# Expert MLP: per-expert counts drive runtime skipping of the third row group in the up and down matmuls

A Trainium2 kernel in Tile, reviewed for correctness before it was run.

## The reference

~~~python
import jax, jax.numpy as jnp
from jax import lax
import numpy as np
D_MODEL = 1024
BATCH = 1
SEQ = 512
DEPTH = 1
DEC_BATCH = 8
DEC_SEQ = 4
PAST_LEN = 256
PAGE_SIZE = 128
D_CONV = 512
CONV_WIDTH = 3
N_HEADS = 8
HEAD_DIM = 64
D_ATTN = N_HEADS * HEAD_DIM
Q_BLOCK = 128
N_GROUPS = 4
EXPERTS_PER_GROUP = 4
N_EXPERTS = N_GROUPS * EXPERTS_PER_GROUP
TOP_K = 2
D_EXPERT = 512
LN_EPS = 1e-5
DEEPNORM_ALPHA = (2 * DEPTH) ** 0.25
DEEPNORM_BETA = (8 * DEPTH) ** -0.25
N_IN = 3 * D_CONV + 3 * D_ATTN + N_HEADS + 2 * D_MODEL
SPLIT_POINTS = (D_CONV, 2 * D_CONV, 3 * D_CONV,
                3 * D_CONV + D_ATTN, 3 * D_CONV + 2 * D_ATTN, 3 * D_CONV + 3 * D_ATTN,
                3 * D_CONV + 3 * D_ATTN + N_HEADS, 3 * D_CONV + 3 * D_ATTN + N_HEADS + D_MODEL)
kernel_name = 'hybrid_conv_fox_hmoe_decode_step'
def layer_norm(x, g, b):
    xf = x.astype(jnp.float32)
    mu = jnp.mean(xf, axis=-1, keepdims=True)
    var = jnp.mean(jnp.square(xf - mu), axis=-1, keepdims=True)
    y = (xf - mu) * lax.rsqrt(var + LN_EPS) * g.astype(jnp.float32) + b.astype(jnp.float32)
    return y.astype(x.dtype)
def short_conv(u_ext, conv_w):
    L = u_ext.shape[1] - (CONV_WIDTH - 1)
    out = conv_w[0] * u_ext[:, 0:L]
    for j in range(1, CONV_WIDTH):
        out = out + conv_w[j] * u_ext[:, j:j + L]
    return out
def fox_attention(q, k, v, logf):
    N, Sq = q.shape[0], q.shape[1]
    Sk = k.shape[1]
    offset = Sk - Sq
    c = jnp.cumsum(logf.astype(jnp.float32), axis=1)
    ck = jnp.transpose(c, (0, 2, 1))
    cq = c[:, offset:]
    kf = k.astype(jnp.float32)
    vf = v.astype(jnp.float32)
    kpos = jnp.arange(Sk)
    qb = min(Q_BLOCK, Sq)
    nb = Sq // qb
    q_blocks = jnp.swapaxes(q.reshape(N, nb, qb, N_HEADS, HEAD_DIM), 0, 1)
    c_blocks = jnp.swapaxes(cq.reshape(N, nb, qb, N_HEADS), 0, 1)
    pos_blocks = (offset + jnp.arange(Sq)).reshape(nb, qb)
    scale = HEAD_DIM ** -0.5
    def block(args):
        qblk, cblk, qpos = args
        s = jnp.einsum('nqhd,nkhd->nhqk', qblk.astype(jnp.float32), kf) * scale
        s = s + jnp.transpose(cblk, (0, 2, 1))[..., None] - ck[:, :, None, :]
        s = jnp.where(kpos[None, :] <= qpos[:, None], s, -1e30)
        p = jax.nn.softmax(s, axis=-1)
        return jnp.einsum('nhqk,nkhd->nqhd', p, vf)
    o = lax.map(block, (q_blocks, c_blocks, pos_blocks))
    return jnp.swapaxes(o, 0, 1).reshape(N, Sq, D_ATTN).astype(q.dtype)
def hier_moe(x, w_group, w_router, w1, w3, w2):
    N, S, D = x.shape
    t = x.reshape(N * S, D)
    gl = (t @ w_group).astype(jnp.float32)
    gp = jax.nn.softmax(gl, axis=-1)
    p_g, g_idx = lax.top_k(gp, 1)
    el = (t @ w_router).astype(jnp.float32).reshape(-1, N_GROUPS, EXPERTS_PER_GROUP)
    el_sel = jnp.take_along_axis(el, g_idx[:, :, None], axis=1)[:, 0]
    ep = jax.nn.softmax(el_sel, axis=-1)
    top_w, top_i = lax.top_k(ep, TOP_K)
    top_w = top_w / jnp.sum(top_w, axis=-1, keepdims=True)
    wts = p_g * top_w
    ids = g_idx * EXPERTS_PER_GROUP + top_i
    gate = jnp.sum(jax.nn.one_hot(ids, N_EXPERTS, dtype=jnp.float32) * wts[..., None], axis=1)
    gate = gate.astype(t.dtype)
    y = jnp.zeros_like(t)
    for e in range(N_EXPERTS):
        h = jax.nn.silu(t @ w1[e]) * (t @ w3[e])
        y = y + gate[:, e:e + 1] * (h @ w2[e])
    return y.reshape(N, S, D)
def layer(x, conv_buf, k_past, v_past, logf_past,
          w_in, b_f, conv_w, w_conv_out, w_attn_out, w_o, ln1_g, ln1_b,
          w_group, w_router, w1, w3, w2, ln2_g, ln2_b):
    N, S, _ = x.shape
    h = x @ w_in
    xc, bg, cg, q, k, v, fg, ga, gb = jnp.split(h, SPLIT_POINTS, axis=-1)
    u = cg * xc
    u_ext = jnp.concatenate([conv_buf.astype(u.dtype), u], axis=1)
    y_a = (bg * short_conv(u_ext, conv_w)) @ w_conv_out
    conv_new = u_ext[:, -(CONV_WIDTH - 1):]
    q = q.reshape(N, S, N_HEADS, HEAD_DIM)
    k = k.reshape(N, S, N_HEADS, HEAD_DIM)
    v = v.reshape(N, S, N_HEADS, HEAD_DIM)
    logf = jax.nn.log_sigmoid(fg.astype(jnp.float32) + b_f.astype(jnp.float32))
    k_all = jnp.concatenate([k_past.astype(k.dtype), k], axis=1)
    v_all = jnp.concatenate([v_past.astype(v.dtype), v], axis=1)
    logf_all = jnp.concatenate([logf_past.astype(jnp.float32), logf], axis=1)
    y_b = fox_attention(q, k_all, v_all, logf_all) @ w_attn_out
    mix = (jax.nn.sigmoid(ga) * y_a + jax.nn.sigmoid(gb) * y_b) @ w_o
    x = layer_norm(DEEPNORM_ALPHA * x + mix, ln1_g, ln1_b)
    x = layer_norm(DEEPNORM_ALPHA * x + hier_moe(x, w_group, w_router, w1, w3, w2), ln2_g, ln2_b)
    return x, k, v, logf, conv_new
def setup_inputs(seed: int = 0) -> dict:
    key = jax.random.key(seed)
    ks = jax.random.split(key, 24)
    n_pages = PAST_LEN // PAGE_SIZE
    n_used = DEC_BATCH * n_pages
    n_pool = n_used + (n_used + 3) // 4
    f32 = jnp.float32
    nrm = lambda k, shape, s: jax.random.normal(k, shape, f32) * s
    page_table = jax.random.permutation(ks[0], n_pool)[:n_used].reshape(DEC_BATCH, n_pages).astype(jnp.int32)
    return {
        'x_prompt': nrm(ks[1], (BATCH, SEQ, D_MODEL), 1.0),
        'x_sample': nrm(ks[2], (DEC_BATCH, DEC_SEQ, D_MODEL), 1.0),
        'cache_k': nrm(ks[3], (DEPTH, n_pool, PAGE_SIZE, N_HEADS, HEAD_DIM), 1.0),
        'cache_v': nrm(ks[4], (DEPTH, n_pool, PAGE_SIZE, N_HEADS, HEAD_DIM), 1.0),
        'cache_logf': jax.nn.log_sigmoid(3.0 + nrm(ks[5], (DEPTH, n_pool, PAGE_SIZE, N_HEADS), 1.0)),
        'state_conv': nrm(ks[6], (DEPTH, DEC_BATCH, CONV_WIDTH - 1, D_CONV), 0.5),
        'page_table': page_table,
        'w_in': nrm(ks[7], (DEPTH, D_MODEL, N_IN), D_MODEL ** -0.5),
        'b_f': 3.0 + nrm(ks[8], (DEPTH, N_HEADS), 0.5),
        'conv_w': nrm(ks[9], (DEPTH, CONV_WIDTH, D_CONV), 0.5),
        'w_conv_out': nrm(ks[10], (DEPTH, D_CONV, D_MODEL), D_CONV ** -0.5),
        'w_attn_out': nrm(ks[11], (DEPTH, D_ATTN, D_MODEL), D_ATTN ** -0.5),
        'w_o': nrm(ks[12], (DEPTH, D_MODEL, D_MODEL), DEEPNORM_BETA * D_MODEL ** -0.5),
        'ln1_g': 1.0 + nrm(ks[13], (DEPTH, D_MODEL), 0.05),
        'ln1_b': nrm(ks[14], (DEPTH, D_MODEL), 0.02),
        'w_group': nrm(ks[15], (DEPTH, D_MODEL, N_GROUPS), D_MODEL ** -0.5),
        'w_router': nrm(ks[16], (DEPTH, D_MODEL, N_EXPERTS), D_MODEL ** -0.5),
        'w1': nrm(ks[17], (DEPTH, N_EXPERTS, D_MODEL, D_EXPERT), D_MODEL ** -0.5),
        'w3': nrm(ks[18], (DEPTH, N_EXPERTS, D_MODEL, D_EXPERT), D_MODEL ** -0.5),
        'w2': nrm(ks[19], (DEPTH, N_EXPERTS, D_EXPERT, D_MODEL), DEEPNORM_BETA * D_EXPERT ** -0.5),
        'ln2_g': 1.0 + nrm(ks[20], (DEPTH, D_MODEL), 0.05),
        'ln2_b': nrm(ks[21], (DEPTH, D_MODEL), 0.02),
    }
def reference(x_prompt, x_sample, cache_k, cache_v, cache_logf, state_conv, page_table,
              w_in, b_f, conv_w, w_conv_out, w_attn_out, w_o, ln1_g, ln1_b,
              w_group, w_router, w1, w3, w2, ln2_g, ln2_b):
    n_pages = page_table.shape[1]
    past_len = n_pages * PAGE_SIZE
    xp, xs = x_prompt, x_sample
    kp_l, vp_l, fp_l, cp_l, ks_l, vs_l, fs_l, cs_l = [], [], [], [], [], [], [], []
    for l in range(DEPTH):
        params = (w_in[l], b_f[l], conv_w[l], w_conv_out[l], w_attn_out[l], w_o[l], ln1_g[l], ln1_b[l],
                  w_group[l], w_router[l], w1[l], w3[l], w2[l], ln2_g[l], ln2_b[l])
        nb = xp.shape[0]
        xp, kp, vp, fp, cp = layer(
            xp, jnp.zeros((nb, CONV_WIDTH - 1, D_CONV), xp.dtype),
            jnp.zeros((nb, 0, N_HEADS, HEAD_DIM), xp.dtype), jnp.zeros((nb, 0, N_HEADS, HEAD_DIM), xp.dtype),
            jnp.zeros((nb, 0, N_HEADS), jnp.float32), *params)
        db = xs.shape[0]
        k_past = cache_k[l][page_table].reshape(db, past_len, N_HEADS, HEAD_DIM)
        v_past = cache_v[l][page_table].reshape(db, past_len, N_HEADS, HEAD_DIM)
        f_past = cache_logf[l][page_table].reshape(db, past_len, N_HEADS)
        xs, ksn, vsn, fsn, csn = layer(xs, state_conv[l], k_past, v_past, f_past, *params)
        kp_l.append(kp); vp_l.append(vp); fp_l.append(fp); cp_l.append(cp)
        ks_l.append(ksn); vs_l.append(vsn); fs_l.append(fsn); cs_l.append(csn)
    return (xp, xs,
            jnp.stack(kp_l), jnp.stack(vp_l), jnp.stack(fp_l), jnp.stack(cp_l),
            jnp.stack(ks_l), jnp.stack(vs_l), jnp.stack(fs_l), jnp.stack(cs_l))
_drawn_inputs = setup_inputs
def setup_inputs(seed=0):
    import zlib
    import numpy as np
    out = dict(_drawn_inputs(seed))
    spreads = {}
    factors = {'cache_logf': 4.753, 'ln2_b': 2.755}
    for name, (base, spread) in spreads.items():
        noise = np.random.default_rng([zlib.crc32(name.encode()), seed]).standard_normal(out[name].shape)
        drawn = base * np.exp(spread * noise) if base else spread * noise
        out[name] = __import__('jax').numpy.asarray(drawn.astype(out[name].dtype))
    for name, factor in factors.items():
        out[name] = (out[name] * factor).astype(out[name].dtype)
    return out
~~~

## The kernel before

This version passed the check below.

Parts that the change does not touch are left out, as marked.

~~~python
from contextlib import ExitStack
import concourse.bass as bass
import concourse.tile as tile
from concourse import mybir
from concourse._compat import with_exitstack
from concourse.masks import make_identity
import concourse._compat as _compat
def _quiet(msg, *args, **kwargs):
    kwargs.pop("level", None)
_compat.warn_once_per_call_stack = _quiet
_compat.log.warn_once_per_call_stack = _quiet
F32 = mybir.dt.float32
F32R = mybir.dt.float32r
BF = mybir.dt.bfloat16
F16 = mybir.dt.float16
I32 = mybir.dt.int32
AF = mybir.ActivationFunctionType
ALU = mybir.AluOpType
AX = mybir.AxisListType.X
PSUM = bass.MemoryType.PSUM
D = 1024
NPR = 512
NSM = 32
T = NPR + NSM
HT = T // 2
NT = 5
NH = 8
HD = 64
PG = 128
NE = 16
NG = 4
EG = 4
NR = NG + NE
DE = 512
EPS = 1e-5
ALPHA = 2.0 ** 0.25
CAP = 96
BIG = 1.0e30
FAR = 1024.0
NRB = 2
NPRE = 6
UN0 = 2
SB = 3
NE0 = 2
TAIL = """add20 add01 mean0- add11 add21 mean1- mean2- square0- inverse0- square1- square2- gain1- copy30 inverse1- gain2-
# ... lines 46 to 48 left out
WB = 4
KC = 2
ORDER = (4, 0, 1, 2, 3)
RING = ["pre"] * NPRE + ["rawb"] * NRB + ["raw"] * 2 + ["whl"] * 4 + ["half"] * 6
LAG = 2
MID = 4
FIRST = (1, 2, 3, 0, 4)
WARM = 8
DIRECT = (0, 2)
LNP = (1, 3)
ZJOB = 2
WK = (6, 4, 7, 5, 3, 16, 3)
XF = 3
VCUT = (0, 2, 5, 8)
RV = (0,)
QK0 = 5
QK1 = 4
XW = 3
CW = 3
X1Q = "gggaa"
ZPE = (3, 4)
AHEAD = 5
THR0 = 20
YB = 2
NXG = 3
VW = 260
LATE = (20, 21)
ACTQ = (19,)
C_XC, C_BG, C_CG, C_Q, C_K, C_V, C_FG, C_GA, C_GB = 0, 512, 1024, 1536, 2048, 2560, 3072, 3080, 4104
@with_exitstack
def layer_kernel(ctx: ExitStack, tc: tile.TileContext, i_, o_):
# ... lines 80 to 114 left out
    const = ctx.enter_context(tc.tile_pool(name="const", bufs=1))
    base_p = ctx.enter_context(tc.tile_pool(name="basep", bufs=1))
    psum = ctx.enter_context(tc.tile_pool(name="psum", bufs=1, space=PSUM))
    ph1 = ExitStack()
    p1 = ph1.enter_context(tc.tile_pool(name="p1", bufs=1))
    pha = ExitStack()
    pa = pha.enter_context(tc.tile_pool(name="pa", bufs=1, side="right"))
    def half(name, shape, dt=F32):
        return base_p.tile(shape, dt, name=name, tag="half", bufs=6)
    def halves_of(name, shape, dt=F32):
        return [half(f"{name}{a}", shape, dt) for a in range(2)]
    def ps_mm(name):
        return psum.tile([128, 2, 512], F32, name=name, tag="mm", bufs=2)
    def ps_s(name):
        return psum.tile([128, 512], F32, name=name, tag="s", bufs=2)
    def ps_t(name):
        return psum.tile([128, 4, 128], F32, name=name, tag="t", bufs=1)
    def ps_o(name):
        return psum.tile([128, 4, 128], F32, name=name, tag="o", bufs=1)
    def ps_4(name):
        return ps_s(name).rearrange("p (a b) -> p a b", a=4)
    def split(src, shape, name, eng=None, rnd=None):
        both = base_p.tile([128, 2] + shape[1:], F32R, name=name + "s", tag="whl", bufs=WB)
# ... lines 138 to 148 left out
    onesb = const.tile([128, 128], BF, name="onesb")
# ... lines 150 to 154 left out
    ident = const.tile([128, 128], F32, name="ident")
    make_identity(nc, ident)
    def f8(name, dt=F32, shape=None):
        return p1.tile(shape or [128, 4, T], dt, name=name, tag="f8", bufs=5)
    def raw_tile(name, w=256):
        return base_p.tile([128, 8, w], F32, name=name, tag="raw", bufs=2)
# ... lines 161 to 178 left out
    bfb = pa.tile([128, NH], F32, name="bfb")
    nc.gpsimd.dma_start(bfb, i_["b_f"].to_broadcast([128, NH]))
    cw = p1.tile([128, 3, 4], F32, name="cw")
    nc.gpsimd.dma_start(cw, i_["conv_w"].rearrange("l j (f p) -> p (l j) f", p=128),
                        allow_slow_non_contiguous=True)
    st_sb = p1.tile([16, 512], F32, name="st_sb", tag="stsb")
    nc.gpsimd.dma_start(st_sb, st_rows)
    ptb = pa.tile([128, 16], I32, name="ptb")
    nc.gpsimd.dma_start(ptb, ptab.rearrange("n j -> (n j)").unsqueeze(0).to_broadcast([128, 16]))
    pt16 = pa.tile([16, 1], I32, name="pt16")
    for j in range(2):
        nc.gpsimd.dma_start(pt16[8 * j:8 * j + 8, :], ptab[:, j:j + 1])
    wrr = const.tile([128, 8, NR], F32, name="wrr")
    nc.gpsimd.dma_start(wrr[:, :, :NG], w_g)
    nc.gpsimd.dma_start(wrr[:, :, NG:], w_r)
    gb = const.tile([128, 2, 8], F32, name="gb")
# ... lines 195 to 212 left out
    smp = pa.tile([128, 8, NSM], F32, name="smp")
    sel = const.tile([128, NSM], F32, name="sel")
# ... lines 215 to 225 left out
    v = pa.tile([128, NT, 512], F32, name="v")
    zf = pa.tile([128, NT, NH], F32, name="zf")
# ... lines 228 to 230 left out
    for un in range(2):
# ... lines 232 to 243 left out
        for t in (range(NT) if un == 0 else (4, 0, 1, 2, 3)):
# ... lines 245 to 260 left out
            else:
                part = pa.tile([128, VW], F32, name="vpart", tag="at_t", bufs=2)
# ... lines 263 to 271 left out
    lft = pa.tile([128, NT, NH], F32, name="lft")
    def fs(name):
        return pa.tile([128, NT * NH], F32, name=name)
# ... lines 275 to 279 left out
    wtab = const.tile([128, 1], F32, name="wtab")
# ... lines 281 to 292 left out
    identb = const.tile([128, 128], BF, name="identb")
    nc.vector.tensor_copy(identb, ident)
    ones = pa.tile([128, 288], F32, name="ones")
    nc.gpsimd.memset(ones, 1.0)
    upto = pa.tile([128, 128], F32, name="upto")
    nc.gpsimd.affine_select(upto, ones[:, :128], pattern=[[1, 128]], compare_op=ALU.is_ge, fill=0.0,
                            base=0, channel_multiplier=-1)
    upto4 = pa.tile([NSM, NSM], F32, name="upto4")
# ... lines 301 to 303 left out
    cmask = pa.tile([128, 128], BF, name="cmask")
# ... lines 305 to 307 left out
    later = pa.tile([128, 128], F32, name="later")
    nc.gpsimd.affine_select(later, ones[:, :128], pattern=[[-1, 128]], compare_op=ALU.is_gt, fill=0.0,
                            base=0, channel_multiplier=1)
    before = const.tile([128, 128], BF, name="before")
    nc.gpsimd.affine_select(before, ones[:, :128], pattern=[[1, 128]], compare_op=ALU.is_gt, fill=0.0,
                            base=0, channel_multiplier=-1)
    rsel = pa.tile([NH, 4, NH, 4], F32, name="rsel")
# ... lines 315 to 317 left out
    prow = const.tile([128, 1], I32, name="prow")
    nc.gpsimd.iota(prow, pattern=[[0, 1]], base=0, channel_multiplier=1)
    pcol = const.tile([128, 1], F32, name="pcol")
    nc.vector.tensor_copy(pcol, prow)
    slot = const.tile([128, CAP], BF, name="slot")
    nc.gpsimd.iota(slot, pattern=[[1, CAP]], base=1, channel_multiplier=0,
                   allow_small_or_imprecise_dtypes=True)
    rn = pa.tile([128, 2], F32, name="rn")
    rni = pa.tile([128, 2], I32, name="rni")
# ... lines 327 to 329 left out
    coln = p1.tile([128, 2, 8, 4], F32, name="coln", tag="trc", bufs=2)
# ... lines 331 to 334 left out
    smask = pa.tile([128, 2, 32], BF, name="smask")
    for g in range(2):
        a = p1.tile([128, 32], F32, name="sma", tag="tra", bufs=2)
        b = p1.tile([128, 32], F32, name="smb", tag="trb", bufs=2)
# ... lines 339 to 344 left out
    pgi = pa.tile([128, 16], I32, name="pgi")
# ... lines 346 to 381 left out
    stT = p1.tile([128, 4, 16], F32, name="stT")
    ych, ycl = f8("ych", F32R), f8("ycl", F32R)
    ctl = p1.tile([128, 4, 2 + 16], F32, name="ctl")
    def conv_steps():
        for un in range(2):
# ... lines 387 to 390 left out
            for c in range(2):
# ... lines 392 to 394 left out
                cg = p1.tile([128, T], F32, name="cg", tag="tra", bufs=2)
# ... lines 396 to 400 left out
                U = p1.tile([128, 2 + NPR + 48], F32, name="U", tag="trb", bufs=2)
# ... lines 402 to 408 left out
                V = p1.tile([128, T], F32, name="V", tag="trc", bufs=2)
# ... lines 410 to 422 left out
            for c in range(2):
# ... lines 424 to 426 left out
                V = vs[c]
# ... lines 428 to 444 left out
    cq = pa.tile([128, 4, NH], F32, name="cq")
    nc.vector.tensor_copy(cq.rearrange("p t h -> p (t h)"), cpv[:, :32])
    esb = pa.tile([NH, NSM], F32, name="esb")
# ... lines 448 to 451 left out
    nege = pa.tile([NH, NSM], F32, name="nege")
# ... lines 453 to 461 left out
    cc = p1.tile([NH, NPR], F32, name="cc", tag="stsb")
# ... lines 463 to 469 left out
    OT = f8("OT")
    ckbs = {}
    qks = {}
    def scores(pr, i):
        if i == 0:
            ckbs[pr] = pa.tile([128, 2, NPR], F32, name="ckb", tag="ckb", bufs=2)
            for hh in range(2):
                nc.gpsimd.dma_start(ckbs[pr][:, hh], cdr[2 * pr + hh:2 * pr + hh + 1, :].to_broadcast([128, NPR]))
        if i == 1:
            both = base_p.tile([128, 2, 2, NPR], F32R, name="qks", tag="whl", bufs=WB)
# ... lines 480 to 485 left out
        nm = pa.tile([128, 3, 2], F32, name="nm", tag="nm", bufs=4)
# ... lines 487 to 500 left out
        for hh in range(2):
            S = Ss[hh]
            h = 2 * pr + hh
            tt = pa.tile([128, 512], F32, name="at_t", tag="at_t", bufs=2)
# ... lines 505 to 507 left out
            pp = pa.tile([128, 512], F32, name="at_p", tag="at_p", bufs=4)
# ... lines 509 to 515 left out
    def weights_t(i, pp):
# ... lines 517 to 520 left out
        pt = pa.tile([128, 2, 512], F32, name="at_pt", tag="at_pt", bufs=2)
# ... lines 522 to 534 left out
    for x, (pr, i) in enumerate(jobs):
        if x == 13:
            lg = pa.tile([16, PG, NH], F32, name="lg", tag="ckb", bufs=2)
            nc.gpsimd.indirect_dma_start(out=lg.rearrange("p a b -> p (a b)"), out_offset=None, in_=cf_rows,
                                         in_offset=bass.IndirectOffsetOnAxis(ap=pt16[:, 0:1], axis=0))
        if x == ZJOB:
            zero = p1.tile([128, 512], F32, name="zero", tag="stsb")
# ... lines 542 to 557 left out
    lt = pa.tile([128, 16, NH], F32, name="lt", tag="lt")
# ... lines 559 to 565 left out
    dd = pa.tile([128, 2, 64], F32, name="dd", tag="dd")
    nc.vector.tensor_copy(dd, dps[:, 0].rearrange("p (a b) -> p a b", a=2))
    for g in range(2):
        tg = NPR + 16 * g
        qbd = pa.tile([128, 4, 4, 32], F32, name="qbd", tag="at_t", bufs=2)
# ... lines 571 to 577 left out
        eqr = pa.tile([NH, 4, NH, 4], F32, name="eqr", tag="eqr")
# ... lines 579 to 582 left out
        dde = pa.tile([128, 2, 32, 4], F32, name="dde", tag="dde")
# ... lines 584 to 586 left out
        S = ps_s("Ss")
# ... lines 588 to 595 left out
        for j in range(2):
            kts = []
            for n in range(4):
# ... lines 599 to 603 left out
                if n % 2 == 0:
                    kts.append(pa.tile([128, 2, 4, 128], F32, name="kt", tag="at_pt", bufs=2))
# ... lines 606 to 612 left out
        nm = pa.tile([128, 3], F32, name="nms", tag="nm", bufs=4)
        nc.vector.tensor_reduce(nm[:, 0:1], S[:, :288], axis=AX, op=ALU.max, negate=True)
        pp = pa.tile([128, 288], F32, name="sp", tag="at_t", bufs=2)
        nc.scalar.activation(pp, S[:, :288], AF.Exp, bias=nm[:, 0:1], accum_out=nm[:, 1:2])
        nc.vector.reciprocal(nm[:, 2:3], nm[:, 1:2])
        if g == 1:
# ... lines 619 to 624 left out
        pt = pa.tile([128, 3, 128], F32, name="spt", tag="at_pt", bufs=2)
# ... lines 626 to 637 left out
        so = pa.tile([128, 512], F32, name="so", tag="at_p", bufs=4)
        nc.vector.tensor_scalar(so, po, nm[:, 2:3], None, op0=ALU.mult)
        run(rest, 1)
        sot = ps_t("sot")
# ... lines 642 to 651 left out
    for t in range(NT):
# ... lines 653 to 656 left out
        ko = pa.tile([128, 4, 128], F32, name="ko", tag="at_p", bufs=4)
# ... lines 658 to 665 left out
    cpo = p1.tile([2, 512], F32, name="cpo", tag="tra", bufs=2)
# ... lines 667 to 671 left out
    cso = p1.tile([16, 512], F32, name="cso", tag="tra", bufs=2)
    nc.vector.tensor_copy(cso, cps[:16].rearrange("p a b -> p (a b)"))
    nc.gpsimd.dma_start(cs_o, cso)
    def raw_4k(src, name, tag="raw"):
        r = base_p.tile([128, 4, 512], F32, name=name, tag=tag, bufs=2)
# ... lines 677 to 679 left out
    pr_p = ctx.enter_context(tc.tile_pool(name="prp", bufs=1, side="right"))
# ... lines 681 to 692 left out
    def raw_load(e, j):
# ... lines 694 to 700 left out
        elif kind == "pre":
            r = pr_p.tile(shape, F32, name=name, tag="pre", bufs=NPRE)
        elif kind == "raw":
            r = base_p.tile(shape, F32, name=name, tag="raw", bufs=2)
        elif kind == "whl":
            r = base_p.tile(shape, F32, name=name, tag="whl", bufs=WB)
        else:
            r = p2.tile(shape, F32, name=name, tag="rawb", bufs=NRB)
        with ExitStack() as st:
            if ring["n"] in LATE:
                st.enter_context(tc.issue_after(first.ins))
# ... lines 712 to 721 left out
        if ring["n"] > THR0:
            for ld in lds:
                tc.add_manual_dep(ld.ins, loads[-1 - AHEAD].ins.name,
                                  mybir.DependencyInfo(mybir.DependencyClass.Sync, mybir.DependencyReason.DATA),
                                  reason="bounded queue of weight loads")
        return r
    units = [(e, j) for e in range(2) for j in range(4)]
    mix = halves_of("mix", [128, 4, T])
    def branch(w_out, c_gate, sh, sl, first):
        late = []
        def output(f, e, wh, wl, c):
            m = mix[f // 4][:, f % 4]
            py = ps_mm("py")
            for hf, cs in halves:
                for k in range(4):
                    mm3(py[:, hf, :HT], wh[:, k, c * 128:(c + 1) * 128], wl[:, k, c * 128:(c + 1) * 128],
                        sh[:, k, cs], sl[:, k, cs], k == 0, k == 3)
            if first:
                nc.vector.tensor_mul(h2(m), h2(e), py[:, :, :HT])
            else:
                nc.vector.tensor_mul(h2(e), h2(e), py[:, :, :HT])
                nc.vector.tensor_add(m, m, e)
        for un in range(4):
# ... lines 745 to 747 left out
            if len(ring["e"]) < NPRE and (un >= UN0 or not first):
                with tc.issue_after(raw_ins[-1].ins):
                    u = units[len(ring["e"])]
                    ring["e"].append((u, raw_load(*u)))
            for c in range(2):
# ... lines 753 to 755 left out
                e = p1.tile([128, T], F32, name="sg", tag=("tra", "trb", "trc")[f % 3], bufs=2)
# ... lines 757 to 779 left out
    p2 = ctx.enter_context(tc.tile_pool(name="p2", bufs=1))
    msm = p2.tile([128, 8, NSM], F32, name="msm", tag="soh", bufs=2)
# ... lines 782 to 785 left out
    for b in range(NXG):
        xgs.append(p2.tile([128, D], F32, name=f"xg{b}"))
# ... lines 788 to 797 left out
    wr3 = p2.tile([128, 2, 8, 32], F32, name="wr3", tag="xgh", bufs=1)
# ... lines 799 to 803 left out
    def small(name, shape, dt=F32):
        return p2.tile([128] + shape, dt, name=name)
# ... lines 806 to 819 left out
    stt = p2.tile([128, NT, 2, 6], F32, name="stt")
    mvs = p2.tile([128, NT, 5], F32, name="mvs")
# ... lines 822 to 830 left out
    warm = p2.tile([128, 1], F32, name="warm")
# ... lines 832 to 839 left out
    lpart = p2.tile([128, NT, 128], F32, name="lpart", tag="xgl", bufs=1)
    for a in (lgt, rank, goh, asb):
        nc.gpsimd.memset(a, 0.0)
    pps = ps_s("pps")
    sums_last = []
    zt_last = {}
    wk = []
    def parts_of(x, n, cm=None):
# ... lines 848 to 855 left out
        zT = p2.tile([128, 4, 128], F32, name="zT", tag=("hh", "hl")[x % 2], bufs=1)
        zt_last[0] = nc.scalar.activation(zT[:, :, :m], pp[:, :, :m], AF.Copy)
        pl = ps_s("pl")
        for k in range(4):
            mm(pl[32 * k:32 * k + 32, :m], wr3[:, 0, 4 * n + k], zT[:, k, :m], start=True, stop=True,
# ... lines 861 to 871 left out
        lg_ = lgt[:m, x]
        nc.vector.scalar_tensor_tensor(lg_, pl[:m, 256:256 + NR], sc[:, 3:4], cm[:m], op0=ALU.mult, op1=ALU.add)
        dv = p2.tile([128, 5, 4, 4], F32, name="dv", tag="dv", bufs=2)
        l5 = lg_.rearrange("p (r j) -> p r j", j=4)
        nc.vector.tensor_sub(dv[:m], l5.unsqueeze(2).to_broadcast([m, 5, 4, 4]),
                             l5.unsqueeze(3).to_broadcast([m, 5, 4, 4]))
        nc.vector.tensor_tensor(dv[:m], dv[:m], thr[:m].unsqueeze(1).to_broadcast([m, 5, 4, 4]), op=ALU.is_gt)
        nc.vector.tensor_reduce(rank[:m, x].rearrange("p (r i) -> p r i", i=4), dv[:m], axis=AX, op=ALU.add)
        nc.vector.tensor_single_scalar(goh[:m, x], rank[:m, x, :NG], 0.0, op=ALU.is_equal)
        nc.vector.scalar_tensor_tensor(asb[:m, x], rank[:m, x, NG:].rearrange("p (g e) -> p g e", g=NG), 1.0,
                                       goh[:m, x].unsqueeze(2).to_broadcast([m, NG, EG]),
                                       op0=ALU.is_le, op1=ALU.mult)
        if x < NT - 1:
            mm(pps[:, (x + 1) * NE:NT * NE],
               onesb, asb[:, x].rearrange("p g e -> p (g e)").unsqueeze(1).to_broadcast([128, NT - 1 - x, NE]),
               start=x == 0, stop=False, skip_group_check=True)
    def ln1_out(x):
# ... lines 889 to 891 left out
        x1 = p2.tile([128, D], F32, name="x1", tag="y", bufs=YB)
# ... lines 893 to 896 left out
        else:
            for a in range(2):
                cs = slice(512 * a, 512 * a + 512)
                with tc.issue_after((cm_last if a else agg_last).ins):
                    nc.vector.scalar_tensor_tensor(x1[:m, cs], res[t][:m, cs], sc[:, 0:1], ln_g[:m, cs],
                                                   op0=ALU.subtract, op1=ALU.mult)
                if a == 0:
                    nc.scalar.activation(x1[:m, cs], x1[:m, cs], AF.Copy, scale=sc[:, 3:4])
                    nc.gpsimd.tensor_add(x1[:m, cs], x1[:m, cs], ln_b[:m, cs])
                else:
                    with tc.issue_after(sums_last[-1].ins):
                        nc.vector.scalar_tensor_tensor(x1[:m, cs], x1[:m, cs], sc[:, 3:4], ln_b[:m, cs],
                                                       op0=ALU.mult, op1=ALU.add)
        q = {"s": nc.sync, "a": nc.scalar, "g": nc.gpsimd}
        rows = slice(t * 128, t * 128 + m)
# ... lines 912 to 921 left out
    for n in range(2):
# ... lines 923 to 928 left out
        for x in (FIRST if n == 0 else range(NT)):
            t = order[x]
            if (n, x) == (0, 3):
                ones2 = p2.tile([128, 128], F32, name="ones2", tag="soh", bufs=2)
                nc.gpsimd.memset(ones2, 1.0)
                wsum = p2.tile([128, 2, 32], F32, name="wsum", tag="dv", bufs=2)
                nc.vector.tensor_reduce(wsum, wr3.rearrange("p a k j -> p a j k"), axis=AX, op=ALU.add)
                pcb = ps_s("pcb")
                mm(pcb[:, :64], ones2, wsum.rearrange("p a j -> p (a j)"), start=True, stop=True)
                nc.vector.tensor_copy(cb.rearrange("p a j -> p (a j)"), pcb[:, :64])
# ... lines 939 to 948 left out
            else:
                part = p2.tile([128, 512], F32, name="opart", tag="su", bufs=1)
                po = sample_rows("pos", msm, lambda k: raw_o[2 * n + k // 4][:, k % 4], 512, part)
            nc.vector.scalar_tensor_tensor(res[t][:m, cs], res[t][:m, cs], ALPHA, po, op0=ALU.mult, op1=ALU.add)
            ln_stats(res[t], m, t, n)
            if n == 1:
                sc, agg_last = ln_scale(m, t)
                cm = p2.tile([128, NR], F32, name="cm", tag="cm", bufs=2)
                nc.vector.scalar_tensor_tensor(sc[:, 4:5], sc[:, 0:1], -1.0, sc[:, 3:4], op0=ALU.mult, op1=ALU.mult)
                cm_last = nc.vector.scalar_tensor_tensor(cm[:m], cb[:m, 0, :NR], sc[:, 4:5], cb[:m, 1, :NR], op0=ALU.mult,
                                               op1=ALU.add)
            if todo:
# ... lines 961 to 964 left out
                    parts_of(x, 1, cm)
                    if x < NT - 1:
                        ln1_out(x)
                todo[-1] = both
    todo.pop()()
    last_x1 = ln1_out(NT - 1)
    flat = "p t e -> p (t e)"
    asf = asb.rearrange("p t g e -> p t (g e)")
    mm(pps[:, :NT * NE], before, asf.rearrange(flat), start=False, stop=True, skip_group_check=True)
    keep_warm(wk[0], WK[3])
    pos = small("pos", [NT, NE], BF)
    nc.vector.scalar_tensor_tensor(pos.rearrange(flat), pps[:, :NT * NE], 1.0, asf.rearrange(flat),
                                   op0=ALU.add, op1=ALU.mult)
    E0 = NE - KC
    yhl, ohT = {}, {}
    gat = small("gat", [NE])
    gat2 = small("gat2", [NE, 2])
    gix = small("gix", [NE], I32)
    onehot = {}
    def onehots(e):
        oh = p2.tile([128, NT, CAP], BF, name="soh", tag="soh", bufs=2)
# ... lines 986 to 989 left out
    def gate_of(e, parts):
        nc.vector.tensor_reduce(gat[:CAP, e:e + 1], parts, axis=AX, op=ALU.add)
        if e < E0:
            nc.scalar.activation(gat2[64:, e, 0:1], gat[:64, e:e + 1], AF.Copy)
            for q in range(4):
# ... lines 995 to 997 left out
    def place(e):
        pmt = ps_s("pmt")
        oh = onehots(e)
        for x in range(NT):
            mm(pmt[:CAP, :5], oh[:, x], mv[:, x, e], start=x == 0, stop=x == NT - 1)
        me = p2.tile([CAP, 1], F32, name="me", tag="me", bufs=2)
# ... lines 1004 to 1010 left out
    def place_early(e):
        oh = onehots(e)
        pm0 = ps_s("pm0")
        for x in range(NT):
            mm(pm0[:CAP, :1], oh[:, x], tokh[:, x:x + 1], start=x == 0, stop=x == NT - 1)
        return to_index(e, pm0[:CAP, :1]), gather(e)
    def gates_early(e):
        oh = onehot[e]
        pg0 = ps_s("pg0")
        for x in range(NT):
            mm(pg0[:CAP, :3], oh[:, x], mv[:, x, e, 2:5], start=x == 0, stop=x == NT - 1)
        gate_of(e, pg0[:CAP, :3])
    gix0, first = place_early(0)
    second = place_early(1)[1]
    keep_warm(wk[0], WK[4])
    gl = lgt[:, :, :NG]
    el = lgt[:, :, NG:]
    oh1 = small("oh1", [NT, NE])
    oh2 = small("oh2", [NT, NE])
    nc.vector.scalar_tensor_tensor(oh1, rank[:, :, NG:], 0.0, asf, op0=ALU.is_equal, op1=ALU.mult)
    nc.vector.tensor_sub(oh2, asf, oh1)
    pick = p2.tile([128, NT, NE], F32, name="pick", tag="dv", bufs=2)
    m1, m2, gm = small("m1", [NT]), small("m2", [NT]), small("gm", [NT])
    nc.vector.tensor_mul(pick, oh1, el)
    nc.vector.tensor_reduce(m1, pick, axis=AX, op=ALU.add)
# ... lines 1036 to 1044 left out
    nc.vector.reciprocal(pg, pg)
    nc.vector.tensor_scalar(pg, pg, 1.0 / ALPHA, None, op0=ALU.mult)
    w2e = small("w2e", [NT])
    nc.vector.tensor_sub(w2e, m2, m1)
# ... lines 1049 to 1057 left out
    gr = p2.tile([128, NT, NE], F32, name="gr", tag="dv", bufs=2)
# ... lines 1059 to 1068 left out
    over = small("over", [NT, NE])
    nc.vector.tensor_scalar(over, pos, float(CAP + 1), None, op0=ALU.is_ge)
    nc.vector.tensor_mul(over, over, gt)
    pmax = small("pmax", [1])
    nc.vector.tensor_reduce(pmax, pos.rearrange(flat), axis=AX, op=ALU.max)
    pmT = ps_s("pmT")
    nc.tensor.transpose(pmT[:1, :128], pmax, ident)
    keep_warm(wk[0], WK[5])
    flag = small("flag", [1])
    nc.vector.tensor_reduce(flag[:1], pmT[:1, :128], axis=AX, op=ALU.max)
    flagi = small("flagi", [1], I32)
    nc.vector.tensor_copy(flagi[:1], flag[:1])
    def rows_by_two(xr):
        return xr.rearrange("c (j p r) -> c j r p", p=128, r=2)
    def x_t(e):
        x = p2.tile([128, 8, CAP], F32, name="xgT", tag=("xgh", "xgl")[e % 2], bufs=1)
# ... lines 1085 to 1100 left out
                nc.scalar.activation(x[:, sl], pp[:, :, :CAP], AF.Copy)
        return x
    def up_round(g, pab, x, raws, ks):
        out = pab.rearrange("p a b -> p (a b)")[:, 256 * g:256 * g + 256].rearrange("p (a b f) -> p a b f", a=2, f=32)
        for k in ks:
            rhs = raws[k // 2][:, :, k % 2].rearrange("p a (b c f) -> p a b c f", c=4, f=32)
            for c in range(4):
                mm(out[32 * c:32 * c + 32], x[:, k, 32 * g:32 * g + 32], rhs[:, :, :, c], start=k == 0 and g != 1,
                   stop=k == 7, skip_group_check=True)
    def up(e, a, pab, x):
        for j in (2 * a, 2 * a + 1):
            raws = {j: raw_e(e, j)}
            for k in (2 * j, 2 * j + 1):
                for g in range(3):
                    up_round(g, pab, x, raws, (k,))
    def glu(pab):
        ab = pab.rearrange("p a b -> p (a b)")[:, :768].rearrange("p (s a c) -> p s a c", s=3, a=2)
        su = p2.tile([128, 3, 128], F32, name="su", tag="su", bufs=1)
        nc.scalar.activation(su, ab[:, :, 0], AF.Silu)
        nc.vector.tensor_mul(su, su, ab[:, :, 1])
        return su
    def h_t(su, tag="hh"):
        h = p2.tile([128, 4, CAP], F32, name="hT", tag=tag, bufs=1)
        h_done.append(nc.vector.transpose(h.rearrange("p b (g s) -> p g b s", g=3),
                                          su.rearrange("p g (b f) -> p g b f", b=4)))
        return h
    h_done = []
    pe_last = []
    def down_round(r, py, h, raws, ks):
        for k in ks:
            for q in range(4):
                g, c = (q % 2, 2 * (q // 2) + r) if r < 2 else (2, q)
                mm(py[32 * q:32 * q + 32, 256 * r:256 * r + 256], h[:, k, 32 * g:32 * g + 32],
                   raws[k // 2][:, k % 2, 256 * c:256 * c + 256], start=k == 0 and r != 1, stop=k == 3,
                   skip_group_check=True)
    def down(e, h):
        y = p2.tile([CAP, D], F32, name="y", tag="y", bufs=YB)
        py = ps_mm("py").rearrange("p a b -> p (a b)")
        for j in range(2):
            raws = {j: raw_e(e, 4 + j)}
            for k in (2 * j, 2 * j + 1):
                for r in range(3):
                    down_round(r, py, h, raws, (k,))
        nc.scalar.activation(y[:64, :512], py[:64, :512], AF.Copy, scale=gat[:64, e:e + 1])
        nc.scalar.activation(y[:64, 512:], py[64:, :512], AF.Copy, scale=gat2[64:, e, 0:1])
        for q in range(4):
            nc.scalar.activation(y[64:, 256 * q:256 * q + 256], py[32 * q:32 * q + 32, 512:768], AF.Copy,
                                 scale=gat2[32 * q:32 * q + 32, e, 1:2])
        nc.gpsimd.indirect_dma_start(out=acc, out_offset=bass.IndirectOffsetOnAxis(ap=gix[:CAP, e:e + 1], axis=0),
                                     in_=y, in_offset=None, bounds_check=T - 1, oob_is_err=False,
                                     compute_op=ALU.add)
    def down_raws(e):
        return [raw_e(e, 4 + j) for j in range(2)]
    def down_mm(py, raws, n, h, ks=range(4)):
        for k in ks:
            pe_last.append(mm(py[:CAP], h[:, k], raws[k // 2][:, k % 2, n * 512:(n + 1) * 512], start=k == 0,
                              stop=k == 3))
    def onehots_t(e):
        if not ohT:
            ohT["all"] = pr_p.tile([CAP, KC, NT, 128], F32R, name="ohT", tag="pre", bufs=NPRE)
        ohp = psum.tile([CAP, NT, 128], BF, name="ohp", tag="o", bufs=1)
        for x in range(NT):
            nc.tensor.transpose(ohp[:, x], onehot[e][:, x], identb)
        ohT[e] = ohT["all"][:, e - E0]
        nc.vector.tensor_copy(ohT[e], ohp)
    def keep_half(e, n, py):
        cs = slice(n * 512, (n + 1) * 512)
        yh, yl = yhl[e][:, 0, cs], yhl[e][:, 1, cs]
        return (nc.scalar.activation(yh, py, AF.Copy, scale=gat[:CAP, e:e + 1]),
                nc.vector.scalar_tensor_tensor(yl, py, gat[:CAP, e:e + 1], yh.bitcast(F32), op0=ALU.mult,
                                               op1=ALU.subtract))
    def down_kept(e, h):
        yhl[e] = p2.tile([CAP, 2, D], F32R, name="yhl", tag="rawb", bufs=NRB)
        raws = down_raws(e)
        for n in range(2):
            py = ps_s("py")
            down_mm(py, raws, n, h)
            keep_half(e, n, py[:CAP])
    nxt = x_t(0)
    keep_warm(wk[0], WK[6])
    su = None
    for e in range(NE):
        pab = ps_mm("pab")
        cur = nxt
        if e == NE - 1:
            ht = h_t(su)
        up(e, 0, pab, cur)
        if e == 0:
            for a in range(2):
# ... lines 1190 to 1197 left out
        if e == NE - 1:
            down_kept(e - 1, ht)
            for a in range(E0, NE - 1):
                onehots_t(a)
        up(e, 1, pab, cur)
        if e + 1 + NXG < NE:
            place(e + 1 + NXG)
            gather(e + 1 + NXG)
        if e == NE - 1:
            su = glu(pab)
            ht2 = h_t(su, "hl")
            with tc.issue_after(h_done[-1].ins):
                onehots_t(e)
        if su is not None and e < NE - 1:
            (down if e - 1 < E0 else down_kept)(e - 1, ht)
        if e < NE - 1:
            su = glu(pab)
        if e == NE // 2:
            top = nc.values_load(flagi[:1, 0:1], min_val=0, max_val=T)
    zt = []
    def z_load(x):
        t = order[x]
        if x % 2 == 0:
            zt.append(pr_p.tile([128, 2, D], F32, name="z", tag="pre", bufs=NPRE))
# ... lines 1222 to 1234 left out
    def z_part(x, e, ns=(0, 1)):
        m = rows_of(order[x])
        for n in ns:
            cs = slice(n * 512, (n + 1) * 512)
            mm(pz[x][n][:m], ohT[e][:, x, :m], yhl[e][:, 1, cs], start=e == E0, stop=False)
            pe_last.append(mm(pz[x][n][:m], ohT[e][:, x, :m], yhl[e][:, 0, cs], start=False,
                              stop=e == NE - 1 and x not in ZPE))
    pz = {}
    def z_bank(x):
        if x == 2:
            pz[x] = [(ps_t, ps_o)[n]("pz2").rearrange("p a b -> p (a b)") for n in range(2)]
        elif x == SB:
            pz[x] = [ps_s("pz3") for n in range(2)]
        else:
            p = ps_mm("pz")
            pz[x] = [p[:, n] for n in range(2)]
        for e in range(E0, NE - 1):
            z_part(x, e)
    for x in range(3):
# ... lines 1254 to 1256 left out
    lw = pr_p.tile([128, 2, D], F32, name="lnw", tag="pre", bufs=NPRE)
# ... lines 1258 to 1264 left out
    junk = p2.tile([128, D], F32, name="junk", tag="y", bufs=YB)
    ws = [p2.tile([128, 8], F32, name=f"ws{t}") for t in range(NT)]
    eps2 = p2.tile([128, 1], F32, name="eps2")
    nc.gpsimd.memset(eps2, EPS / ALPHA ** 2)
    class Rows:
# ... lines 1270 to 1275 left out
        def add(self, n, pz):
            self.keep(nc.vector.scalar_tensor_tensor(self.half(n), self.half(n), 1.0, pz[n][:self.m], op0=ALU.mult,
                                                     op1=ALU.add, accum_out=(self.s, self.s2)[n]))
        def copy(self, n, pz):
            self.keep(nc.scalar.activation(self.half(n), pz[n][:self.m], AF.Copy, accum_out=(self.s, self.s2)[n]))
        def mean(self):
            self.keep(nc.vector.tensor_scalar(self.nm, self.s, self.s2, -1.0 / D, op0=ALU.add, op1=ALU.mult))
        def square(self):
            self.keep(nc.scalar.activation(junk[:self.m], self.z, AF.Square, bias=self.nm, accum_out=self.q))
            self.keep(nc.scalar.activation(self.r, self.q, AF.Sqrt, bias=eps2[:self.m], scale=1.0 / D))
        def inverse(self):
            self.keep(nc.vector.reciprocal(self.r, self.r))
        def factor(self, eng):
            k = self.keep
            k(eng.tensor_scalar(self.v, self.q, 1.0 / D, EPS / ALPHA ** 2, op0=ALU.mult, op1=ALU.add))
            if eng is nc.vector:
                self.inverse()
            if eng is nc.vector:
                k(eng.scalar_tensor_tensor(self.f, self.v, self.r, self.r, op0=ALU.mult, op1=ALU.mult))
            else:
                k(eng.tensor_mul(self.f, self.v, self.r))
                k(eng.tensor_mul(self.f, self.f, self.r))
            k(eng.tensor_scalar(self.f, self.f, -0.5, 1.5, op0=ALU.mult, op1=ALU.add))
            k(eng.tensor_mul(self.f, self.f, self.r))
        def gain(self):
            self.keep(nc.vector.scalar_tensor_tensor(self.z, self.z, self.nm, ln_g[:self.m], op0=ALU.add,
                                                     op1=ALU.mult))
        def offset(self):
            self.keep(nc.vector.scalar_tensor_tensor(self.z, self.z, self.f, ln_b[:self.m], op0=ALU.mult,
                                                     op1=ALU.add))
        def offset_half(self, n):
            self.keep(nc.vector.scalar_tensor_tensor(self.half(n), self.half(n), self.f,
                                                     ln_b[:self.m, n * 512:(n + 1) * 512], op0=ALU.mult, op1=ALU.add))
            dst = (y_p[self.t * 128:(self.t + 1) * 128] if self.t < 4 else y_s)[:, n * 512:(n + 1) * 512]
            self.keep((nc.sync, nc.scalar)[n].dma_start(dst, self.half(n)))
# ... lines 1311 to 1314 left out
        def norm_pool(self):
            self.keep(nc.gpsimd.tensor_mul(self.nf, self.nm, self.f))
            self.keep(nc.gpsimd.tensor_scalar(self.z, self.z, self.f, self.nf, op0=ALU.mult, op1=ALU.add))
        def gain_pool(self):
            self.keep(nc.gpsimd.tensor_mul(self.z, self.z, ln_g[:self.m]))
# ... lines 1320 to 1323 left out
    yhl[e] = p2.tile([CAP, 2, D], F32R, name="yhl", tag="rawb", bufs=NRB)
    py = ps_s("py")
    raws = down_raws(e)
    down_mm(py, raws, 0, ht2)
    keep_half(e, 0, py[:CAP])
    py = ps_s("py")
    down_mm(py, raws, 1, ht2, range(2))
    for x in range(NE0):
        z_part(x, e, (0,))
    down_mm(py, raws, 1, ht2, range(2, 4))
    for x in range(NE0):
        rows[x].add(0, pz[x])
    for i in keep_half(e, 1, py[:CAP]):
        tc.keep_in_program_order(i)
    with tc.issue_after(pe_last[-1].ins):
        for x in range(NE0, 3):
            z_part(x, e, (0,))
    with tc.issue_after(pe_last[-1].ins):
        for x in range(3):
            z_part(x, e, (1,))
    for x in (3, 4):
        with tc.issue_after(pe_last[-1].ins):
            z_bank(x)
            z_part(x, e)
# ... lines 1348 to 1361 left out
    with tc.If(top > CAP):
        for e in range(E0, NE):
            yo = p2.tile([CAP, D], F32, name="yo", tag="xgl", bufs=1)
# ... lines 1365 to 1379 left out
        with tc.For_i(0, NE, 1) as e:
            gov = p2.tile([128, NT], F32, name="gov")
# ... lines 1382 to 1389 left out
            for n in range(2):
                wt = base_p.tile([128, 1, 4, 512], F32, name="wt2", tag="raw", bufs=2)
                nc.sync.dma_start(wt, w2[:, bass.ds(e, 1), :, n * 512:(n + 1) * 512])
                wdn.append(wt)
            for t in range(NT):
                m = rows_of(t)
                xt = p2.tile([128, D], F32, name="xt", tag="xgl", bufs=1)
                nc.sync.dma_start(xt[:m], x1d[t * 128:t * 128 + m, :])
                xT = p2.tile([128, 8, 128], F32, name="xoT", tag="xgh", bufs=1)
                for q in range(2):
# ... lines 1400 to 1403 left out
                    nc.scalar.activation(xT[:, 4 * q:4 * q + 4, :m], pp[:, :, :m], AF.Copy)
                pab = ps_mm("pabo")
                for i in range(2):
                    for k in range(8):
                        mm(pab[:m, i], xT[:, k, :m], wup[i][k // 4][:, 0, k % 4 // 2, k % 2], start=k == 0, stop=k == 7)
                su = p2.tile([128, 512], F32, name="suo", tag="su", bufs=1)
                nc.scalar.activation(su[:m], pab[:m, 0], AF.Silu)
                nc.vector.tensor_mul(su[:m], su[:m], pab[:m, 1])
                pp = ps_o("hoT")
                for k in range(4):
                    nc.tensor.transpose(pp[:, k, :m], su[:m, k * 128:(k + 1) * 128], ident[:m, :m])
                hT = p2.tile([128, 4, 128], F32, name="hoT", tag="hh", bufs=1)
                nc.scalar.activation(hT[:, :, :m], pp[:, :, :m], AF.Copy)
                for n in range(2):
                    cs = slice(n * 512, (n + 1) * 512)
                    py = ps_s("pyo")
                    for k in range(4):
                        mm(py[:m], hT[:, k, :m], wdn[n][:, 0, k], start=k == 0, stop=k == 3)
                    nc.vector.scalar_tensor_tensor(base[t][:m, cs], py[:m], gov[:m, order.index(t):order.index(t) + 1], base[t][:m, cs],
                                                   op0=ALU.mult, op1=ALU.add)
        for t in range(NT):
            r = Rows(t, base[t])
# ... lines 1426 to 1433 left out
_INS = ['x_prompt', 'x_sample', 'cache_k', 'cache_v', 'cache_logf', 'state_conv', 'page_table',
        'w_in', 'b_f', 'conv_w', 'w_conv_out', 'w_attn_out', 'w_o', 'ln1_g', 'ln1_b',
        'w_group', 'w_router', 'w1', 'w3', 'w2', 'ln2_g', 'ln2_b']
_OUTS = [((1, 512, 1024), 'float32'), ((8, 4, 1024), 'float32'),
# ... lines 1438 to 1440 left out
def kernel(**inputs):
    import numpy as _np
    import concourse.bacc as _bacc
    import concourse.tile as _tile
    from concourse import mybir as _mybir
    from concourse.bass_utils import run_bass_kernel_spmd as _run
    nc = _bacc.Bacc("TRN2", target_bir_lowering=False, num_devices=1)
    arrays, ins, outs = {}, {}, []
    for name in _INS:
        a = _np.ascontiguousarray(inputs[name])
        arrays[f"in_{name}_dram"] = a
        ins[name] = nc.dram_tensor(f"in_{name}_dram", a.shape, _mybir.dt.from_np(a.dtype), kind="ExternalInput").ap()
    for i, (shape, dtype) in enumerate(_OUTS):
        dt = _mybir.dt.from_np(_np.dtype(dtype))
        outs.append(nc.dram_tensor(f"out_{i}_dram", shape, dt, kind="ExternalOutput").ap())
    with _tile.TileContext(nc) as tc:
        layer_kernel(tc, ins, outs)
    r = _run(nc, [arrays], core_ids=[0])
    return tuple(r.results[0][f"out_{i}_dram"] for i in range(len(_OUTS)))
~~~

## The change

Each expert has 96 slots, computed as three groups of 32, but many experts receive 64 tokens or fewer and leave the last group empty. The change counts the tokens per expert with ones-matmuls and packs the sixteen "more than 64" decisions into one integer. It loads that integer into a TensorE register and wraps the third group's up and down matmuls in a conditional block. Experts 0 to 13 then skip a third of their TensorE work when the group is empty, while the last two, which use the kept path, always run it.

~~~diff
--- before.py
+++ after.py
@@ -970,8 +970,11 @@
     last_x1 = ln1_out(NT - 1)
     flat = "p t e -> p (t e)"
     asf = asb.rearrange("p t g e -> p t (g e)")
     mm(pps[:, :NT * NE], before, asf.rearrange(flat), start=False, stop=True, skip_group_check=True)
+    full = ps_s("full")
+    for x in range(NT):
+        mm(full[:, :NE], onesb, asf[:, x], start=x == 0, stop=x == NT - 1)
     keep_warm(wk[0], WK[3])
     pos = small("pos", [NT, NE], BF)
     nc.vector.scalar_tensor_tensor(pos.rearrange(flat), pps[:, :NT * NE], 1.0, asf.rearrange(flat),
                                    op0=ALU.add, op1=ALU.mult)
@@ -1022,8 +1025,17 @@
         gate_of(e, pg0[:CAP, :3])
     gix0, first = place_early(0)
     second = place_early(1)[1]
     keep_warm(wk[0], WK[4])
+    bits = p2.tile([1, NE], F32, name="bits")
+    many = p2.tile([1, 2], F32, name="many")
+    manyi = p2.tile([1, 1], I32, name="manyi")
+    for e in range(NE):
+        nc.gpsimd.memset(bits[:, e:e + 1], float(2 ** e))
+    nc.vector.scalar_tensor_tensor(bits, full[:1, :NE], 64.0, bits, op0=ALU.is_gt, op1=ALU.mult,
+                                   accum_out=many[:, 0:1])
+    nc.vector.tensor_copy(manyi, many[:, 0:1])
+    third_of = nc.values_load(manyi[:1, 0:1], engines=[mybir.EngineType.PE], min_val=0, max_val=2 ** NE - 1)
     gl = lgt[:, :, :NG]
     el = lgt[:, :, NG:]
     oh1 = small("oh1", [NT, NE])
     oh2 = small("oh2", [NT, NE])
@@ -1106,14 +1118,19 @@
             rhs = raws[k // 2][:, :, k % 2].rearrange("p a (b c f) -> p a b c f", c=4, f=32)
             for c in range(4):
                 mm(out[32 * c:32 * c + 32], x[:, k, 32 * g:32 * g + 32], rhs[:, :, :, c], start=k == 0 and g != 1,
                    stop=k == 7, skip_group_check=True)
+    def third(e):
+        return tc.If((third_of >> e) & 1 > 0) if e < E0 else ExitStack()
     def up(e, a, pab, x):
         for j in (2 * a, 2 * a + 1):
             raws = {j: raw_e(e, j)}
-            for k in (2 * j, 2 * j + 1):
-                for g in range(3):
+            ks = (2 * j, 2 * j + 1)
+            for k in ks:
+                for g in range(2):
                     up_round(g, pab, x, raws, (k,))
+            with third(e):
+                up_round(2, pab, x, raws, ks)
     def glu(pab):
         ab = pab.rearrange("p a b -> p (a b)")[:, :768].rearrange("p (s a c) -> p s a c", s=3, a=2)
         su = p2.tile([128, 3, 128], F32, name="su", tag="su", bufs=1)
         nc.scalar.activation(su, ab[:, :, 0], AF.Silu)
@@ -1137,11 +1154,14 @@
         y = p2.tile([CAP, D], F32, name="y", tag="y", bufs=YB)
         py = ps_mm("py").rearrange("p a b -> p (a b)")
         for j in range(2):
             raws = {j: raw_e(e, 4 + j)}
-            for k in (2 * j, 2 * j + 1):
-                for r in range(3):
+            ks = (2 * j, 2 * j + 1)
+            for k in ks:
+                for r in range(2):
                     down_round(r, py, h, raws, (k,))
+            with third(e):
+                down_round(2, py, h, raws, ks)
         nc.scalar.activation(y[:64, :512], py[:64, :512], AF.Copy, scale=gat[:64, e:e + 1])
         nc.scalar.activation(y[:64, 512:], py[64:, :512], AF.Copy, scale=gat2[64:, e, 0:1])
         for q in range(4):
             nc.scalar.activation(y[64:, 256 * q:256 * q + 256], py[32 * q:32 * q + 32, 512:768], AF.Copy,
~~~

## The check

The check is the build for the chip, then a run in the instruction-level simulator with its race detector on. The run must end, and the outputs must be finite and agree with the reference within bounds. The ways it can end:

A. it passes
B. a data race: two accesses to the same memory (SBUF, PSUM or DRAM) that nothing orders, a PSUM bank conflict among them
C. a semaphore race: a wait that different increments can meet, or an increment or clear that is not ordered with a wait and can change what the wait sees
D. deadlock or hang: instructions wait on each other for ever, whether the build finds the cycle, the simulator stops, or the run times out
E. NaN or inf turns up in an output or on the way
F. wrong values: finite, but they differ from the reference by more than the check allows
G. a read of memory that was never written or still holds another tile's data, or an access out of bounds
H. the build refuses the kernel: no space, an operand or instruction that the hardware rules do not allow, or a check of the builder such as low-precision accumulation
I. the chip stops the program with an error

## The review, before the run

**PSUM `pab`, third group (least trusted).** `up_round` with g=2 writes `pab` flat columns 512:768, which is bank 1, columns 0:256. After the change its only writer sits under `with third(e)`.

The reader is unchanged. `glu` takes `pab...[:, :768]`, and `nc.scalar.activation(su, ab[:, :, 0], AF.Silu)` reads s=0, 1 and 2 for every expert. The following `tensor_mul` reads `ab[:, :, 1]` over the same three groups. Nothing clears bank 1, no Else branch fills it, and `glu` is not narrowed when the bit is 0.

With the block skipped, this `pab` has written only 0:512. Columns 512:768 still hold whatever earlier `mm` tile last used the slot, since `pab` and `py` share two slots. The Trainium skill's PSUM page says a start flag clears bits, not data, and here even that start matmul is skipped. The simulator refuses a read of bytes that belong to an earlier tile.

**Is the block ever skipped?** There are 544 tokens with two experts each, so 1088 assignments over 16 experts, a mean of 68. The threshold is 64. A spread of about eight makes it very unlikely that all fourteen conditional experts exceed 64. The first one at or below 64 reaches `glu` with its third group unwritten.

**PSUM `py`, third group.** `down` has the same hole. `down_round(2, ...)` is conditional, but the four copies from `py[32 * q:32 * q + 32, 512:768]` into `y[64:]` always run. A zero gate would make finite stale values harmless arithmetically, but it does not make the read legal. `glu` for the same expert comes first.

**Accumulation flags: safe.** g=0 starts bank 0, and g=1 relies on that with `g != 1`. g=2 has bank 1 to itself, with start at k=0 in the first conditional block. All blocks of one expert share one condition, so start and later k are taken or skipped together. Moving g=2 after both k values does not change its sum.

**Counts: safe.** `full` sums `asf[:, x]` over five tiles through `onesb`. Unused rows of the sample tile are zero from the memset of `asb`. Slots are one-based (`base=1`), so a count of 64 fills rows 0 to 63 and `is_gt` 64.0 is the right boundary.

**Packed bits: safe.** The powers sum to at most 65535, exact in fp32 and in the int32 copy. `accum_out` has to add, as it does in `Rows.add`; op1 here is a multiply. Python parses `(third_of >> e) & 1 > 0` as the masked bit compared with 0.

**Slots of tag "s": safe as shown.** `pps` and `full` hold both slots until `pos` has read `pps`. The two `pm0` tiles can then take turns in the freed slot while `full` waits for the `bits` instruction. That instruction needs only `full` and the memsets, so no cycle appears.

**Conditional blocks.** Their bodies contain only matmuls, and the register is loaded on PE alone. `raw_e` stays outside, so weight loads and ring positions do not depend on the branch. Remaining doubts are the builder's handling of shift and mask on a loaded value, a PE-only condition, and 84 blocks (14 experts, six each) around the bounded load queue. No shown line makes these fail.

**SBUF.** Three tiny tiles are added to `p2`. A space failure is possible but nothing shown points to it.

**Numerics.** If stale reads were tolerated, skipped rows would be empty slots with gate 0, so the outputs would probably agree.

Chances: A 10%, B 1%, C 3%, D 8%, E 3%, F 2%, G 62%, H 10%, I 1%.

Forecast: G.

## The result

The version read memory that it had not written, or went out of bounds.

~~~text
RuntimeError: Attempt to read data for psum tensor pab_4997 (id: 214) accessed memory that's potentially conflicting with
  - py_4175 (line 127, id: 174)
  - pos_4510 (line 127, id: 190)
~~~

## The repair

A later version passed the same check. Against the failing version:

~~~diff
--- before.py
+++ after.py
@@ -1113,18 +1113,25 @@
                 nc.scalar.activation(x[:, sl], pp[:, :, :CAP], AF.Copy)
         return x
     def up_round(g, pab, x, raws, ks):
         out = pab.rearrange("p a b -> p (a b)")[:, 256 * g:256 * g + 256].rearrange("p (a b f) -> p a b f", a=2, f=32)
         for k in ks:
             rhs = raws[k // 2][:, :, k % 2].rearrange("p a (b c f) -> p a b c f", c=4, f=32)
             for c in range(4):
                 mm(out[32 * c:32 * c + 32], x[:, k, 32 * g:32 * g + 32], rhs[:, :, :, c], start=k == 0 and g != 1,
                    stop=k == 7, skip_group_check=True)
+    banks = [ps_mm("moe") for a in range(2)]
+    for b in banks:
+        nc.vector.memset(b[:, 1, :256], 0.0)
+    turn = []
+    def bank():
+        turn.append(0)
+        return banks[len(turn) % 2]
     def third(e):
         return tc.If((third_of >> e) & 1 > 0) if e < E0 else ExitStack()
     def up(e, a, pab, x):
         for j in (2 * a, 2 * a + 1):
             raws = {j: raw_e(e, j)}
             ks = (2 * j, 2 * j + 1)
             for k in ks:
                 for g in range(2):
                     up_round(g, pab, x, raws, (k,))
@@ -1146,19 +1153,19 @@
     def down_round(r, py, h, raws, ks):
         for k in ks:
             for q in range(4):
                 g, c = (q % 2, 2 * (q // 2) + r) if r < 2 else (2, q)
                 mm(py[32 * q:32 * q + 32, 256 * r:256 * r + 256], h[:, k, 32 * g:32 * g + 32],
                    raws[k // 2][:, k % 2, 256 * c:256 * c + 256], start=k == 0 and r != 1, stop=k == 3,
                    skip_group_check=True)
     def down(e, h):
         y = p2.tile([CAP, D], F32, name="y", tag="y", bufs=YB)
-        py = ps_mm("py").rearrange("p a b -> p (a b)")
+        py = bank().rearrange("p a b -> p (a b)")
         for j in range(2):
             raws = {j: raw_e(e, 4 + j)}
             ks = (2 * j, 2 * j + 1)
             for k in ks:
                 for r in range(2):
                     down_round(r, py, h, raws, (k,))
             with third(e):
                 down_round(2, py, h, raws, ks)
         nc.scalar.activation(y[:64, :512], py[:64, :512], AF.Copy, scale=gat[:64, e:e + 1])
@@ -1194,19 +1201,19 @@
         raws = down_raws(e)
         for n in range(2):
             py = ps_s("py")
             down_mm(py, raws, n, h)
             keep_half(e, n, py[:CAP])
     nxt = x_t(0)
     keep_warm(wk[0], WK[6])
     su = None
     for e in range(NE):
-        pab = ps_mm("pab")
+        pab = bank()
         cur = nxt
         if e == NE - 1:
             ht = h_t(su)
         up(e, 0, pab, cur)
         if e == 0:
             for a in range(2):
                 gates_early(a)
             for a in range(2, NXG + 1):
                 place(a)
~~~

## Which parts matter

Each of these was run through the same check:

- only the part of the repair at lines 1122 to 1122 (from `def third(e):`) of the failing version: read memory that it had not written, or went out of bounds, as before
- the repair without its part at lines 1155 to 1155 (from `py = ps_mm("py").rearrange("p a b -> p (a b)")`) of the failing version: deadlocked ("DeadlockException: Deadlock detected! / Tile py_5367 (needed by I-5370, InstMatmult from kernel.py::1157) is waiting for a slot of tag 'mm' of pool 'psum' (bufs=2); all of that tag's slots are held by moe_4981, moe_4982. / Tile hT_5502 (needed by I-5503, InstStreamTranspose from kernel.py::1148) is waiting for a slot of tag 'hh' of pool 'p2' (bufs=1); all of that tag's slots are held by hT_5267.")
- the repair without its part at lines 1203 to 1203 (from `pab = ps_mm("pab")`) of the failing version: deadlocked ("DeadlockException: Deadlock detected! / Tile pab_5001 (needed by I-5002, InstMatmult from kernel.py::1120) is waiting for a slot of tag 'mm' of pool 'psum' (bufs=2); all of that tag's slots are held by moe_4981, moe_4982. / Tile wd_5843 (needed by I-5844, InstDMACopy from kernel.py::720) is waiting for a slot of tag 'pre' of pool 'prp' (bufs=6); all of that tag's slots are held by we_3174, we_3342, we_3522, we_3692, we_3864, we_4034.")

## Why

The fault is a conditional producer with an unconditional consumer. `with third(e):` wraps the only matmuls that write the third group of `pab`: `up_round(2, pab, x, raws, ks)`. For g=2 the flat slice is 512:768, which is bank 1, columns 0:256, on all 128 partitions. `glu` did not change. It takes `[:, :768]` and `nc.scalar.activation(su, ab[:, :, 0], AF.Silu)` reads all three groups.

When an expert's bit is 0, those 256 columns are never written under that `pab`. They still belong to the tiles that last wrote the slot, and the read of `pab_4997` is refused.

The named owners fit. Line 127 is the `return` of `ps_mm`, so both are PSUM tiles of tag `mm`. `pos_4510` is therefore not the SBUF `pos`. Its name matches `sample_rows("pos", ...)`, whose body is left out. `py_4175` matches the `py` of `branch`, whose `mm3(py[:, hf, :HT], ...)` writes columns 0:272 of each bank and so covers the disputed range.

Both owners precede the expert loop, and `pab` of e=0 and e=1 come before the first `down`. The failing tile is therefore one of those two. The deadlocked run without the `pab` change reports `pab_5001`. Four extra numbers, for two `moe` tiles and presumably two memsets, lead back to 4997, which points to e=0.

`down` has the same hole: `down_round(2, ...)` is conditional, while four copies always read `py[..., 512:768]`. No run reached it as the first failure.

The repair makes two tiles once, `banks = [ps_mm("moe") for a in range(2)]`, zeroes `b[:, 1, :256]` in each, and has both `pab` and `py` use them through `bank()`. The third region is then always data of the tile being read: zeros, or finite sums from an earlier use. Counting `turn`, `pab(0)` gets `banks[1]`. From trip 1 on, `pab` gets `banks[0]` and `py` gets `banks[1]`.

The runs show that the first part alone is not enough and that the build deadlocks without either of the other two, which call the `bank()` that the first part defines.
- With the tiles and memsets alone, the read still fails. Nothing uses `banks` afterwards, so a fresh `pab` tile takes a slot and has not written its own third group. The zeroing counts only for the tile that is read.
- Without the `py` line, the build deadlocks. The `moe` tiles come first in code order and are held for the `pab` of later trips. The later `py_5367` finds both `mm` slots held, and the trips that would release them cannot finish without that `down`. The wait of `hT_5502` on `hT_5267` fits this, since a blocked `down` does not finish reading its `h`.
- Without the `pab` line, the `moe` tiles again come first and are held for `down`. The later `pab_5001` waits for a slot, and those `down` calls need the result of `pab`. The weight tile `wd_5843` waits behind the stalled `up` work.

This cures the illegal read, but it does not make the skipped rows meaningful. `glu` still reads the leftovers in `pab`. `down` then skips the third group of `h`, but its four copies still read the leftovers in `py`, and `gat2[..., e, 1:2]` multiplies those by the gate. An empty slot has an all-zero one-hot column, so its gate is 0, and 0 times a finite number is 0. When the block does run, `start` at k=0 overwrites the old contents.

The count, the packed bits, the register load and the reordering of g=2 are the same in the passing version. They are not the fault. The evidence does not show the expert's count or the exact columns refused. An Else branch that writes zeros, or a narrowed `glu`, was not run.

## On a chip

Probably no harm to the outputs: the skill's PSUM page says bytes a matmul does not write keep their old data, so the read would return finite leftovers, which the zero gate of the empty slots cancels. That rests on this page and on the code. It was not run on a chip, and a NaN or inf left in those bytes of `py` would come out of the multiplication by 0 as NaN.

## The review in hindsight

The forecast and the cause were right. The deciding step was to set the conditional writer against the unchanged reader: "After the change its only writer sits under `with third(e)`", then "Nothing clears bank 1, no Else branch fills it, and `glu` is not narrowed when the bit is 0."

It then estimated that the skip would very likely happen, with 1088 assignments over 16 experts, a mean of 68 against a threshold of 64. It also placed `glu` ahead of `down` as the first failing reader, and the message names `pab`.

The closing remark that the stale rows would probably do no numerical harm is consistent with the repair, which passes while still letting skipped rows carry leftovers. No real flaw shows in the review.

## What to carry to other kernels

When a write is put under a runtime condition, list every reader of those bytes and ask what they read when the branch is not taken. Either the reader must be skipped or narrowed too, or the same tile must hold a defined value on that path as well; check also what that value does downstream. Initialising the physical slot through another tile does not count for this check, as the run with the memsets alone showed. If tiles are made persistent to keep such a value, every other user of that tag that is needed while they are held must move onto them or still find a free slot; the two repairs that moved only one of `pab` and `py` deadlocked on this.
